# A change to a kernel

A Trainium2 kernel in raw Bass. Each change is traced through the code before it is run; then its result is given, and at the end why.

## The inputs

From the reference program:

~~~python
D_MODEL = 1024
BATCH = 1
SEQ = 256
DEPTH = 2
HEAD_DIM = 64
N_Q_HEADS = 8
N_KV_HEADS = 2
GQA_GROUP = N_Q_HEADS // N_KV_HEADS
ATTN_WIDTH = N_Q_HEADS * HEAD_DIM
KV_WIDTH = N_KV_HEADS * HEAD_DIM
WINDOW = 128
BLOCK = 128
CONV_WIDTH = D_MODEL - ATTN_WIDTH
CONV_KERNEL = 31
IN_PROJ_WIDTH = ATTN_WIDTH + 2 * KV_WIDTH + 2 * CONV_WIDTH
D_FF_DENSE = 2816
N_EXPERTS = 8
TOP_K = 2
D_FF_EXPERT = 3584
N_DENSE = (DEPTH + 1) // 2
N_MOE = DEPTH // 2
NORM_EPS = 1e-6
kernel_name = "hybrid_swa_sink_conformer_moe"
_drawn_inputs = setup_inputs
def setup_inputs(seed: int = 0) -> dict:
    key = jax.random.key(seed)
    ks = jax.random.split(key, 24)
    f32 = jnp.float32
    nrm = lambda k, shape, scale: jax.random.normal(k, shape, f32) * scale
    return {
        "x": nrm(ks[0], (BATCH, SEQ, D_MODEL), 1.0),
        "attn_norm_g": 1.0 + nrm(ks[1], (DEPTH, D_MODEL), 0.02),
        "w_in": nrm(ks[2], (DEPTH, D_MODEL, IN_PROJ_WIDTH), D_MODEL ** -0.5),
        "q_norm_g": 1.0 + nrm(ks[3], (DEPTH, HEAD_DIM), 0.02),
        "k_norm_g": 1.0 + nrm(ks[4], (DEPTH, HEAD_DIM), 0.02),
        "sinks": nrm(ks[5], (DEPTH, N_Q_HEADS), 0.5),
        "conv_w": nrm(ks[6], (DEPTH, CONV_KERNEL, CONV_WIDTH), CONV_KERNEL ** -0.5),
        "conv_b": nrm(ks[7], (DEPTH, CONV_WIDTH), 0.02),
        "conv_ln_g": 1.0 + nrm(ks[8], (DEPTH, CONV_WIDTH), 0.02),
        "conv_ln_b": nrm(ks[9], (DEPTH, CONV_WIDTH), 0.02),
        "w_out": nrm(ks[10], (DEPTH, D_MODEL, D_MODEL), D_MODEL ** -0.5),
        "ffn_norm_g": 1.0 + nrm(ks[11], (DEPTH, D_MODEL), 0.02),
        "dense_w_gate": nrm(ks[12], (N_DENSE, D_MODEL, D_FF_DENSE), D_MODEL ** -0.5),
        "dense_w_up": nrm(ks[13], (N_DENSE, D_MODEL, D_FF_DENSE), D_MODEL ** -0.5),
        "dense_w_down": nrm(ks[14], (N_DENSE, D_FF_DENSE, D_MODEL), D_FF_DENSE ** -0.5),
        "w_router": nrm(ks[15], (N_MOE, D_MODEL, N_EXPERTS), D_MODEL ** -0.5),
        "moe_w_gate": nrm(ks[16], (N_MOE, N_EXPERTS, D_MODEL, D_FF_EXPERT), D_MODEL ** -0.5),
        "moe_w_up": nrm(ks[17], (N_MOE, N_EXPERTS, D_MODEL, D_FF_EXPERT), D_MODEL ** -0.5),
        "moe_w_down": nrm(ks[18], (N_MOE, N_EXPERTS, D_FF_EXPERT, D_MODEL), D_FF_EXPERT ** -0.5),
    }
def setup_inputs(seed=0):
    import zlib
    import numpy as np
    out = dict(_drawn_inputs(seed))
    spreads = {}
    factors = {'q_norm_g': 3.058, 'k_norm_g': 5.324, 'sinks': 2.879}
    for name, (base, spread) in spreads.items():
        noise = np.random.default_rng([zlib.crc32(name.encode()), seed]).standard_normal(out[name].shape)
        drawn = base * np.exp(spread * noise) if base else spread * noise
        out[name] = __import__('jax').numpy.asarray(drawn.astype(out[name].dtype))
    for name, factor in factors.items():
        out[name] = (out[name] * factor).astype(out[name].dtype)
    return out
~~~

## The kernel

This version passes the check below. Parts that the changes do not touch are left out, as marked.

~~~python
from contextlib import ExitStack
import concourse.bass as bass
from concourse import mybir
F32 = mybir.dt.float32
F32R = mybir.dt.float32r
I32 = mybir.dt.int32
ALU = mybir.AluOpType
ACT = mybir.ActivationFunctionType
AX = mybir.AxisListType
P = 128
WINDOW = 128
RAW_RING = 6
PART_RING = 3
SLOT = 2048
TERMS = ((0, 0), (0, 1), (1, 0))
def hybrid_trunk(nc, x, attn_norm_g, w_in, q_norm_g, k_norm_g, sinks, conv_w, conv_b, conv_ln_g,
                 conv_ln_b, w_out, ffn_norm_g, dense_w_gate, dense_w_up, dense_w_down,
                 w_router, moe_w_gate, moe_w_up, moe_w_down, out):
    _, S, D = x.shape
    L, _, IN_W = w_in.shape
    HD = q_norm_g.shape[1]
    NH = sinks.shape[1]
    TAPS, CW = conv_w.shape[1], conv_w.shape[2]
    AW = NH * HD
    KVW = (IN_W - AW - 2 * CW) // 2
    NKV = KVW // HD
    DFF = dense_w_gate.shape[2]
    NE, EFF = moe_w_gate.shape[1], moe_w_gate.shape[3]
    NB = S // P
    KC = D // P
    CC = CW // P
    HP = NH // 2
    PAD = TAPS - 1
    EPS = 1e-6
    NPRM = TAPS + 3
    assert NB == 2 and KC == 8 and CC == 4 and HD == 64 and NKV == 2 and NH == 8 and L == 2
    FRONT_SLOTS = 11
    DG = DFF // 256
    EG = EFF // 512
    S_FRONT = [0, FRONT_SLOTS + 3 * DG]
    S_DENSE = FRONT_SLOTS
    S_MOE = S_FRONT[1] + FRONT_SLOTS
    PAIR = 6 * 2 * EG
    S_OVER = S_MOE + NE * EG * 6
    OVER = 6 * EG
    def at(i, per, const):
        return const if i is None else i * per + const
    with ExitStack() as ctx:
        def sb(name, shape, dt=F32):
            return ctx.enter_context(nc.sbuf_tensor(name, shape, dt))
        def sem(name):
            return ctx.enter_context(nc.semaphore(name))
        raw = sb("raw", [P, RAW_RING, SLOT])
        w_part = [sb("w_high", [P, PART_RING, SLOT], F32R), sb("w_low", [P, PART_RING, SLOT], F32R)]
        xr = sb("xr", [P, NB, D])
        h_td = sb("h_td", [P, NB, D])
        hT = [sb("hT_high", [P, KC, S], F32R), sb("hT_low", [P, KC, S], F32R)]
        cat = [sb("cat_high", [P, KC, S], F32R), sb("cat_low", [P, KC, S], F32R)]
        act_part = [sb("act_high", [P, 2, 512], F32R), sb("act_low", [P, 2, 512], F32R)]
        gnorm = sb("gnorm", [P, 2, D])
        hpad = sb("hpad", [P, CC, PAD + S])
        cacc = sb("cacc", [P, CC, S])
        v_sb = sb("v_sb", [P, NB, KVW])
        sc0 = sb("sc0", [P, NH, P + 1])
        work_a = sb("work_a", [P, 3072])
        work_b = sb("work_b", [P, NH * (2 * P + 1)])
        warm = sb("warm", [P, 2])
        ndist = sb("ndist", [P, 2 * P])
        ident = sb("ident", [P, P])
        ones = sb("ones", [P, P])
        mean_w = sb("mean_w", [P, P])
        tri = sb("tri", [P, P])
        pcol = sb("pcol", [P, L, CC, NPRM])
        qkg = sb("qkg", [P, 2, L])
        sink_b = sb("sink_b", [P, L, NH])
        eps_t = sb("eps_t", [P, 1])
        ss = sb("ss", [P, 4, NB])
        rms = sb("rms", [P, 4, NB])
        rstd = sb("rstd", [P, 4, NB])
        qkss = sb("qkss", [P, NB * (NH + NKV)])
        qkr = sb("qkr", [P, NB * (NH + NKV)])
        mx = sb("mx", [P, NB, NH])
        psums = sb("psums", [P, NB, NH])
        pinv = sb("pinv", [P, NB, NH])
        wr = sb("wr", [P, KC, NE])
        iota_c = sb("iota_c", [P, P])
        base_e = sb("base_e", [P, NE])
        base_ei = sb("base_ei", [P, NE], I32)
        tri8 = sb("tri8", [P, NE, NE])
        lg = sb("lg", [P, NB, NE])
# ... lines 91 to 109 left out
        ps = ctx.enter_context(nc.psum_tensor("ps", [P, 8, 512], F32))
        MAX_OVER = (2 * S) // (P + 1)
        y_dram = nc.dram_tensor("y_slots", ((NE + MAX_OVER) * P, D), F32, kind="Internal").ap()
        zero_r = sb("zero_r", [P, P], F32R)
        CONST_LOADS = 16 * 11
        DVE_CONSTS = 5
        GATHER_AT = 3
        h_flat = h_td[:, :, :].rearrange("p b d -> p (b d)")
        sig = h_flat[:, 0:CC * S].rearrange("p (c t) -> p c t", c=CC)
        q_n = h_flat[:, 0:NB * AW].rearrange("p (b n) -> p b n", b=NB)
        q_sq = h_flat[:, D:D + NB * AW].rearrange("p (b n) -> p b n", b=NB)
# ... lines 121 to 129 left out
        HEAD_COLS = L * CC * NPRM
# ... lines 131 to 163 left out
        glu_done = sem("glu_done")
        conv_dve = sem("conv_dve")
        conv_pool = sem("conv_pool")
        product_done = sem("product_done")
        qk_sq_done = sem("qk_sq_done")
# ... lines 169 to 181 left out
        p_turned = sem("p_turned")
        pT_done = sem("pT_done")
        pv_done = sem("pv_done")
        cat_high_done = sem("cat_high_done")
        cat_low_done = sem("cat_low_done")
        ln_sum = sem("ln_sum")
        ln_step = sem("ln_step")
        ln_sq_done = sem("ln_sq_done")
        ln_sd_done = sem("ln_sd_done")
# ... lines 191 to 228 left out
        VAL, GATE = AW + 2 * KVW, AW + 2 * KVW + CW
        def passes_in_all(eng):
            eng.wait_ge(over_ready, 1)
            return eng.value_load(before_i[0:1, NE:NE + 1], min_val=0, max_val=MAX_OVER)
        def overflow_passes(eng, n_passes, one_pass):
            with eng.If(n_passes > 0):
                with eng.Fori(0, NE) as e:
                    over = eng.value_load(over_i[0:1, bass.ds(e, 1)], min_val=0, max_val=1)
                    with eng.If(over > 0):
                        m = eng.value_load(before_i[0:1, bass.ds(e, 1)], min_val=0, max_val=MAX_OVER - 1)
                        one_pass(e, m)
                eng.sem_inc(passes_ended, 1)
        def head_place(h):
            return h % 2 * (NH // 2) + h // 2
        def raw_slot(s, k):
            return raw[:, s % RAW_RING, :].rearrange("p (k n) -> p k n", k=k)
        def part_slot(part, s, k):
            return w_part[part][:, s % PART_RING, :].rearrange("p (k n) -> p k n", k=k)
        block = ctx.enter_context(nc.Block())
        @block.sync
        def _(sp):
            def load(s, src, k, i=None, per=0):
                if s >= RAW_RING:
                    sp.wait_ge(w_low_done, at(i, per, s - RAW_RING + 1))
                if i is not None:
                    sp.sem_inc(slot_claimed, 1)
                sp.dma_start(raw_slot(s, k), src).then_inc(landed[s % RAW_RING], 16)
            def front(l):
                b = S_FRONT[l]
                for n, col in enumerate((VAL, GATE, 0)):
                    for j in range(2):
                        load(b + 2 * n + j, w_in_v[l, :, 4 * j:4 * j + 4, col:col + 512], 4)
                    if l == 0 and n == 0:
                        constants()
                load(b + 6, w_in_v[l, :, :, AW:AW + 2 * KVW], 8)
                for j in range(4):
                    load(b + 7 + j, w_out_v[l, :, 2 * j:2 * j + 2, :], 2)
            def dense_gate_up(s, col, i=None):
                load(s, dg_v[:, :, bass.ds(col, 256)], 8, i, 6)
                load(s + 1, du_v[:, :, bass.ds(col, 256)], 8, i, 6)
            def dense_down(s, row, i=None):
                load(s, dd_v[:, bass.ds(row, 2), :], 2, i, 6)
            def gate_up(s, e, g, i, per):
                for n, v in enumerate((eg_v, eu_v)):
                    for j in range(2):
                        load(s + 2 * n + j, v[e, :, 4 * j:4 * j + 4, 512 * g:512 * g + 512], 4, i, per)
            def down(s, e, g, i, per):
                for j in range(2):
                    load(s + j, ed_v[e, :, 4 * g + 2 * j:4 * g + 2 * j + 2, :], 2, i, per)
            def expert_steps(s, experts, following, i, per):
                groups = [(e, g) for e in experts for g in range(EG)]
                for n, (e, g) in enumerate(groups):
                    after = groups[n + 1] if n + 1 < len(groups) else following
                    if after is not None:
                        gate_up(s + 6 * n, *after, i, per)
                    down(s + 6 * n + (4 if after is not None else 0), e, g, i, per)
            def bcast(ap):
                return ap.partition_broadcast(P)
            def constants():
                sp.dma_start(prm[0:TAPS, :, :], conv_w.rearrange("l k c -> k l c")).then_inc(consts_loaded, 16)
                for r, v in enumerate((conv_b, conv_ln_g, conv_ln_b)):
                    sp.dma_start(prm[TAPS + r:TAPS + r + 1, :, :], v.rearrange("(o l) c -> o l c", o=1)).then_inc(consts_loaded, 16)
                for r in range(2):
                    for n, g in enumerate((q_norm_g, k_norm_g)):
                        sp.dma_start(head_rows[n * L:(n + 1) * L, r * HD:(r + 1) * HD], g).then_inc(consts_loaded, 16)
                for l in range(L):
                    sp.dma_start(sink_b[:, l, :], bcast(sinks[l])).then_inc(consts_loaded, 16)
                sp.dma_start(wr[:, :, :], w_router.rearrange("o (k p) e -> p (o k) e", p=P)).then_inc(consts_loaded, 16)
# ... lines 297 to 310 left out
            def one_pass(e, m):
                gate_up(S_OVER, e, 0, m, OVER)
                expert_steps(S_OVER + 4, (e,), None, m, OVER)
# ... lines 314 to 322 left out
        def _(pool):
# ... lines 324 to 345 left out
            pool.affine_select(out=ndist[:, :], in_=ndist[:, :], compare_op=ALU.is_ge, fill=-1e30, base=WINDOW - 1 - P,
                               pattern=[[1, 2 * P]], channel_multiplier=-1).then_inc(pool_consts, 1)
            def conv(l):
                for tap in range(1, TAPS):
                    n = TAPS * l + tap
                    pool.wait_ge(product_done, 2 * (n + 1))
                    if tap > 1:
                        pool.wait_ge(conv_pool, n - 1 - l)
                    pool.tensor_tensor(cacc[:, 2:4, :], cacc[:, 2:4, :], products[tap % 4], ALU.add).then_inc(conv_pool, 1)
                pool.wait_ge(conv_pool, (TAPS - 1) * (l + 1))
                pool.dma_start(gnorm[:, 1, :], ffn_norm_g[l].partition_broadcast(P)).then_inc(gain_loaded[1], 16)
            conv(0)
            pool.wait_ge(cat_low_done, 4)
            pool.memset(cacc[:, :, :], 0.0).then_inc(pool_consts, 1)
            pool.wait_ge(pool_consts, 13)
            for m in range(MAX_OVER):
                pool.dma_start(y_dram[(NE + m) * P:(NE + m + 1) * P, :], cacc[:, :, :].rearrange("p c t -> p (c t)")).then_inc(zeros_stored, 16)
            pool.wait_ge(zeros_stored, 16 * MAX_OVER)
            conv(1)
            n_passes = passes_in_all(pool)
            def store(m):
                pool.wait_ge(y_copied, m + 2)
                pool.dma_start(y_dram[bass.ds(m * P, P), :], y_sb).then_inc(y_stored, 16)
                pool.wait_ge(y_stored, (m + 1) * 16)
                pool.sem_inc(y_free, 1)
# ... lines 371 to 382 left out
        def _(act):
            def high(s, i=None, per=0):
                act.wait_ge(landed[s % RAW_RING], at(i, per // RAW_RING * 16, 16 * (s // RAW_RING + 1)))
                if s >= PART_RING:
                    act.wait_ge(w_used, at(i, per, s - PART_RING + 1))
                act.activation(w_part[0][:, s % PART_RING, :], raw[:, s % RAW_RING, :], ACT.Copy).then_inc(w_high_done, 1)
            def norm(q, slots, split=True):
                for b in range(NB):
# ... lines 391 to 395 left out
                    act.wait_ge(sq_done, 2 * q + b + 1)
                    act.activation(rms[:, q, b:b + 1], ss[:, q, b:b + 1], ACT.Sqrt, scale=1.0 / D, bias=eps_t[:, :]).then_inc(rms_done, 1)
                for j in range(KC // 2):
                    if j % 2 == 0 and j // 2 < len(slots):
                        high(slots[j // 2])
                    act.wait_ge(h_turned, 4 * q + j + 1)
                    src = ps[:, j, :].rearrange("p (k t) -> p k t", k=2)
                    if split:
                        act.activation(hT[0][:, 2 * j:2 * j + 2, :], src, ACT.Copy).then_inc(hT_high_done, 1)
                    else:
                        act.activation(hT_plain[:, 2 * j:2 * j + 2, :], src, ACT.Copy).then_inc(hT_plain_done, 1)
            def multiply(l, first, end):
                for tap in range(first, end):
                    if tap > 4:
                        act.wait_ge(conv_pool, (TAPS - 1) * l + tap - 4)
                    for c in range(2, CC):
                        w = pcol[:, l, c, tap:tap + 1]
                        src = hpad[:, c, tap:tap + S]
                        if tap == 0:
                            act.activation(cacc[:, c, :], src, ACT.Identity, scale=w, bias=pcol[:, l, c, TAPS:TAPS + 1]).then_inc(product_done, 1)
                        else:
                            act.activation(products[tap % 4][:, c - 2, :], src, ACT.Copy, scale=w).then_inc(product_done, 1)
            def load_table(function):
                act.activation(warm[:, 0:1], eps_t[:, :], function)
            def front(l):
                b = S_FRONT[l]
                if l == 0:
                    norm(0, (0, 1))
                    high(2)
                else:
                    norm(2, (b + 2,))
                high(b + 3)
                high(b + 4)
                high(b + 5)
                act.wait_ge(w_used, b + 4)
                act.activation(sig, ps[:, 6:8, :].rearrange("p a (c t) -> p (a c) t", c=2), ACT.Sigmoid).then_inc(sig_done, 1)
                high(b + 6)
                act.wait_ge(glu_done, l + 1)
                if l == 0:
                    act.wait_ge(prm_ready, 3)
                else:
                    act.wait_ge(zeros_stored, 16 * MAX_OVER)
                multiply(l, 0, 5)
                high(b + 7)
                act.wait_ge(w_used, b + 6)
                act.activation(q_sq, ps[:, 0:2, :], ACT.Square).then_inc(qk_sq_done, 1)
                multiply(l, 5, 8)
                load_table(ACT.Sqrt)
                act.wait_ge(w_used, b + 7)
                kv = ps[:, 2, :].rearrange("p (b n) -> p b n", b=NB)
                act.activation(k_sq, kv[:, :, 0:KVW], ACT.Square).then_inc(qk_sq_done, 1)
                act.wait_ge(qk_ss_done, 2 * l + 2)
                act.activation(qkr[:, :], qkss[:, :], ACT.Sqrt, scale=1.0 / HD, bias=eps_t[:, :]).then_inc(qk_rms_done, 1)
                multiply(l, 8, 10)
                multiply(l, 10, 11)
# ... lines 451 to 453 left out
                multiply(l, 11, 12)
                act.wait_ge(qk_turned, 2 * l + 2)
                act.activation(qT[:, :, :], ps[:, 4:6, :].rearrange("p a (j t) -> p (a j) t", j=2), ACT.Copy, scale=qkg[:, 0, l:l + 1]).then_inc(qkT_done, 1)
                multiply(l, 12, 16)
                high(b + 8)
                multiply(l, 16, 21)
                load_table(ACT.Exp)
                for t in range(NB):
                    if t:
                        multiply(l, 21, 28)
                    act.wait_ge(max_done, NB * l + t + 1)
                    for h in range(NH):
                        act.activation(scores[t][:, h, :], scores[t][:, h, :], ACT.Exp, bias=mx[:, t, h:h + 1],
                                       accum_out=psums[:, t, h:h + 1]).then_inc(exp_done, 1)
                for m in range(3):
                    act.wait_ge(p_turned, 3 * l + m + 1)
                    bank = (4, 0, 2)[m]
                    act.activation(pT[:, m, :, :], ps[:, bank:bank + 2, :].rearrange("p a (h q) -> p (a h) q", h=4), ACT.Copy).then_inc(pT_done, 1)
                    if m == 0:
                        multiply(l, 28, TAPS)
                for t in range(NB):
                    act.wait_ge(pv_done, NB * l + t + 1)
                    act.activation(cat[0][:, 0:HP, t * P:(t + 1) * P], ps[:, 6 + t, :].rearrange("p (j q) -> p j q", j=HP), ACT.Copy).then_inc(cat_high_done, 1)
                high(b + 9)
                load_table(ACT.Sqrt)
                act.wait_ge(ln_step, 2 * l + 1)
                act.activation(ln_sq, cacc[:, :, :], ACT.Square).then_inc(ln_sq_done, 1)
                act.wait_ge(ln_sum, 2 * l + 2)
                act.activation(ln_sd, ps[:, 1, 0:S], ACT.Sqrt, bias=eps_t[:, :]).then_inc(ln_sd_done, 1)
                high(b + 10)
                load_table(ACT.Silu)
                act.wait_ge(ln_step, 2 * l + 2)
                for c in range(CC):
                    act.activation(cacc[:, c, :], cacc[:, c, :], ACT.Silu, scale=pcol[:, l, c, TAPS + 1:TAPS + 2],
                                   bias=pcol[:, l, c, TAPS + 2:TAPS + 3]).then_inc(silu_c, 1)
                    if c % 2:
                        act.wait_ge(silu_c, CC * l + c + 1)
                        act.activation(cat[0][:, CC + c - 1:CC + c + 1, :], cacc[:, c - 1:c + 1, :], ACT.Copy).then_inc(cat_high_done, 1)
                load_table(ACT.Sqrt)
            def gather_high(i, per, e):
                for j in range(2):
                    act.wait_ge(gathered, at(i, 2 * per, 2 * e + j + 1))
                    act.activation(xg[0][:, 4 * j:4 * j + 4, e % 2, :], ps[:, (3, 6)[j], :].rearrange("p (k c) -> p k c", k=4), ACT.Copy).then_inc(xg_high_done, 1)
            def expert_steps(s, n, e, experts, following, i, pers):
                per_s, per_n, per_e = pers
                for k in range(experts * EG):
                    last = k == experts * EG - 1 and not following
                    t = s + 6 * k
                    if not last:
                        high(t + 2, i, per_s)
                    act.wait_ge(act_turned, at(i, per_n, n + k + 1))
                    act.activation(act_part[0][:, k % 2, :], ps[:, 2, :], ACT.Copy).then_inc(act_high_done, 1)
                    if not last:
                        high(t + 3, i, per_s)
                        act.wait_ge(w_used, at(i, per_s, t + 2))
                        act.activation(silu_t, ps[:, 0, :], ACT.Silu).then_inc(silu_done, 1)
                        high(t + 4, i, per_s)
                        high(t + 5, i, per_s)
                        if k % EG == GATHER_AT and (k // EG + 1 < experts or following):
                            gather_high(i, per_e, e + k // EG + 1)
                        high(t + 6, i, per_s)
                        high(t + 7, i, per_s)
                    if k % EG == EG - 1:
# ... lines 517 to 527 left out
            act.wait_ge(w_used, b + 1)
            act.activation(silu_t, ps[:, 0, :], ACT.Silu).then_inc(silu_done, 1)
            high(b + 3)
            act.wait_ge(prod_done, 1)
            act.activation(act_part[0][:, 0, :], prod_t, ACT.Copy).then_inc(act_high_done, 1)
            high(b + 4)
            with act.Fori(0, (DG - 1) // 2) as i:
                for u in range(2):
                    t = b + 2 + 3 * u
                    act.wait_ge(w_used, at(i, 6, t + 1))
                    act.activation(silu_t, ps[:, 2 * (1 - u), :], ACT.Silu).then_inc(silu_done, 1)
                    high(t + 3, i, 6)
                    high(t + 4, i, 6)
# ... lines 541 to 547 left out
            act.wait_ge(zdiff_done, 1)
            act.activation(zt[:, :], zt[:, :], ACT.Exp).then_inc(z_done, 1)
            gather_high(None, 0, 0)
            high(S_MOE + 3)
            n_passes = passes_in_all(act)
            act.wait_ge(w_used, S_MOE + 2)
            act.activation(silu_t, ps[:, 0, :], ACT.Silu).then_inc(silu_done, 1)
            high(S_MOE + 4)
            high(S_MOE + 5)
# ... lines 557 to 559 left out
            def one_pass(e, m):
                for j in range(3):
                    high(S_OVER + j, m, OVER)
                gather_high(m, 1, NE)
                high(S_OVER + 3, m, OVER)
                act.wait_ge(w_used, at(m, OVER, S_OVER + 2))
                act.activation(silu_t, ps[:, 0, :], ACT.Silu).then_inc(silu_done, 1)
                high(S_OVER + 4, m, OVER)
                high(S_OVER + 5, m, OVER)
                expert_steps(S_OVER + 4, NE * EG, NE, 1, False, m, (OVER, EG, 1))
            overflow_passes(act, n_passes, one_pass)
        @block.vector
        def _(dve):
            steps = [0]
            def link(ins):
                steps[0] += 1
                ins.then_inc(dve_step, 1)
                dve.wait_ge(dve_step, steps[0])
            def low(s, i=None, per=0):
                dve.wait_ge(w_high_done, at(i, per, s + 1))
                r, q = s % RAW_RING, s % PART_RING
                dve.tensor_tensor(w_part[1][:, q, :], raw[:, r, :], w_part[0][:, q, :], ALU.subtract).then_inc(w_low_done, 1)
            def norm(q, slots, split=True):
                if q > 0:
# ... lines 584 to 595 left out
                if split:
                    for j in range(KC // 2):
# ... lines 598 to 600 left out
                        dve.tensor_tensor(hT[1][:, 2 * j:2 * j + 2, :], ps[:, j, :].rearrange("p (k t) -> p k t", k=2),
                                          hT[0][:, 2 * j:2 * j + 2, :], ALU.subtract).then_inc(hT_low_done, 1)
                if q > 0:
                    for slot in slots:
                        low(slot)
            def conv(l, first, end):
                for tap in range(first, end):
                    for c in range(2):
                        n = 2 * (TAPS * l + tap) + c
                        w = pcol[:, l, c, tap:tap + 1]
                        src = hpad[:, c, tap:tap + S]
                        if tap == 0:
                            dve.tensor_scalar(cacc[:, c, :], src, w, pcol[:, l, c, TAPS:TAPS + 1],
                                              ALU.mult, ALU.add).then_inc(conv_dve, 1)
                        else:
                            dve.wait_ge(conv_dve, n - 1)
                            dve.scalar_tensor_tensor(out=cacc[:, c, :], in0=src, scalar=w, in1=cacc[:, c, :],
                                                     op0=ALU.mult, op1=ALU.add).then_inc(conv_dve, 1)
            def bias_and_max(l, t):
                n = P * (t + 1)
                dve.wait_ge(pool_consts, 12)
                dve.wait_ge(scored, NB * l + t + 1)
                banks = ps[:, 0:4, :] if t else ps[:, 6:8, :]
                raw_s = banks.rearrange("p a (h s) -> p (a h) s", s=n)
                for h in range(NH):
                    dve.scalar_tensor_tensor(out=scores[t][:, h, 0:n], in0=ndist[:, 2 * P - n:2 * P], scalar=2.0 ** (-8.0 * (h + 1) / NH),
                                             in1=raw_s[:, head_place(h), :], op0=ALU.mult, op1=ALU.add).then_inc(biased, 1)
                dve.tensor_copy(scores[t][:, :, n], sink_b[:, l, :]).then_inc(biased, 1)
                dve.wait_ge(biased, (NH + 1) * (NB * l + t + 1))
                link(dve.tensor_reduce(mx[:, t, :], scores[t], AX.X, ALU.max))
                dve.tensor_scalar(mx[:, t, :], mx[:, t, :], -1.0, None, ALU.mult).then_inc(max_done, 1)
            def normalise(l, t):
                n = P * (t + 1)
                dve.wait_ge(exp_done, NH * (NB * l + t + 1))
                link(dve.reciprocal(pinv[:, t, :], psums[:, t, :]))
                dve.tensor_tensor(scores[t][:, :, 0:n], scores[t][:, :, 0:n],
                                  pinv[:, t, :].unsqueeze(2).to_broadcast([P, NH, n]), ALU.mult).then_inc(probs_done, 1)
            def front(l):
                b = S_FRONT[l]
# ... lines 640 to 652 left out
                    dve.tensor_copy(pcol[:, :, :, :].rearrange("p l c n -> p (l c n)"), ps[:, 3, 0:HEAD_COLS]).then_inc(prm_ready, 1)
                    dve.tensor_scalar(qkg[:, 0, :], ps[:, 3, HEAD_COLS:HEAD_COLS + L], HD ** -0.5, None, ALU.mult).then_inc(prm_ready, 1)
                    dve.tensor_copy(qkg[:, 1, :], ps[:, 3, HEAD_COLS + L:HEAD_COLS + 2 * L]).then_inc(prm_ready, 1)
                    dve.wait_ge(prm_ready, 3)
                else:
                    dve.wait_ge(zeros_stored, 16 * MAX_OVER)
                conv(l, 0, 5)
                dve.wait_ge(qk_sq_done, 2 * l + 1)
                dve.tensor_reduce(qkss[:, 0:NB * NH], q_sq.rearrange("p b (h d) -> p (b h) d", d=HD), AX.X, ALU.add).then_inc(qk_ss_done, 1)
                conv(l, 5, 7)
                dve.wait_ge(qk_sq_done, 2 * l + 2)
                dve.tensor_reduce(qkss[:, NB * NH:], k_sq.rearrange("p b (h d) -> p (b h) d", d=HD), AX.X, ALU.add).then_inc(qk_ss_done, 1)
                dve.wait_ge(qk_rms_done, l + 1)
                link(dve.reciprocal(qkr[:, :], qkr[:, :]))
                kr = qkr[:, NB * NH:].rearrange("p (b g) -> p b g", b=NB).unsqueeze(3).to_broadcast([P, NB, NKV, HD])
                k_ps = ps[:, 2, :].rearrange("p (b m d) -> p b m d", b=NB, d=HD)[:, :, 0:NKV, :]
                for r in range(2):
                    dve.tensor_tensor(kdup[:, :, :, r, :], k_ps, kr, ALU.mult).then_inc(qk_ready, 1)
                q3 = q_n.rearrange("p b (h d) -> p (b h) d", d=HD)
                dve.tensor_tensor(q3, ps[:, 0:2, :].rearrange("p b (h d) -> p (b h) d", d=HD),
                                  qkr[:, 0:NB * NH].unsqueeze(2).to_broadcast([P, NB * NH, HD]), ALU.mult).then_inc(qk_ready, 1)
                conv(l, 7, 16)
                bias_and_max(l, 0)
                conv(l, 16, 20)
                normalise(l, 0)
                bias_and_max(l, 1)
                conv(l, 20, 24)
                normalise(l, 1)
                conv(l, 24, TAPS)
                for t in range(NB):
                    if t:
                        low(b + 7)
                    dve.wait_ge(cat_high_done, 4 * l + t + 1)
                    dve.tensor_tensor(cat[1][:, 0:HP, t * P:(t + 1) * P], ps[:, 6 + t, :].rearrange("p (j q) -> p j q", j=HP),
                                      cat[0][:, 0:HP, t * P:(t + 1) * P], ALU.subtract).then_inc(cat_low_done, 1)
                dve.wait_ge(ln_sum, 2 * l + 1)
                dve.tensor_tensor(cacc[:, :, :], cacc[:, :, :], ps[:, 0, 0:S].unsqueeze(1).to_broadcast([P, CC, S]), ALU.subtract).then_inc(ln_step, 1)
                low(b + 8)
                low(b + 9)
                dve.wait_ge(ln_sd_done, l + 1)
                link(dve.reciprocal(ln_r, ln_sd))
                dve.tensor_tensor(cacc[:, :, :], cacc[:, :, :], ln_r.unsqueeze(1).to_broadcast([P, CC, S]), ALU.mult).then_inc(ln_step, 1)
                low(b + 10)
                for c in range(0, CC, 2):
                    dve.wait_ge(cat_high_done, 4 * l + 3 + c // 2)
                    dve.tensor_tensor(cat[1][:, CC + c:CC + c + 2, :], cacc[:, c:c + 2, :], cat[0][:, CC + c:CC + c + 2, :], ALU.subtract).then_inc(cat_low_done, 1)
            def route():
                dve.wait_ge(routed, 1)
                link(dve.tensor_copy(lg[:, :, :], ps[:, 4, 0:NB * NE].rearrange("p (b e) -> p b e", b=NB)))
                mine = lg[:, :, :].unsqueeze(3).to_broadcast([P, NB, NE, NE])
                other = lg[:, :, :].unsqueeze(2).to_broadcast([P, NB, NE, NE])
                dve.tensor_tensor(cmp_a[:, :, :, :], other, mine, ALU.is_gt)
                link(dve.tensor_tensor(cmp_b[:, :, :, :], other, mine, ALU.is_equal))
                link(dve.tensor_tensor(cmp_b[:, :, :, :], cmp_b[:, :, :, :], tri8[:, :, :].unsqueeze(1).to_broadcast([P, NB, NE, NE]), ALU.mult))
                link(dve.tensor_tensor(cmp_a[:, :, :, :], cmp_a[:, :, :, :], cmp_b[:, :, :, :], ALU.add))
                link(dve.tensor_reduce(rank[:, :, :], cmp_a[:, :, :, :], AX.X, ALU.add))
                link(dve.tensor_scalar(sel[:, :, :], rank[:, :, :], 2.0, None, ALU.is_lt))
                dve.sem_inc(sel_done, 1)
                for r in range(2):
                    link(dve.tensor_scalar(selr[:, r], rank[:, :, :], float(r), None, ALU.is_equal))
                for r in range(2):
                    link(dve.tensor_tensor(tmp8[:, r], selr[:, r], lg[:, :, :], ALU.mult))
                link(dve.tensor_reduce(top_l[:, :, :], tmp8[:, :, :, :], AX.X, ALU.add))
                dve.tensor_tensor(zt[:, :], top_l[:, 1], top_l[:, 0], ALU.subtract).then_inc(zdiff_done, 1)
                dve.wait_ge(counted, 1)
                link(dve.tensor_copy(pos[:, :, :], ps[:, 5, 0:NB * NE].rearrange("p (b e) -> p b e", b=NB)))
                link(dve.scalar_tensor_tensor(out=possel[:, :, :], in0=pos[:, :, :], scalar=1.0, in1=sel[:, :, :], op0=ALU.add, op1=ALU.mult))
                link(dve.tensor_scalar(possel[:, :, :], possel[:, :, :], -1.0, None, ALU.add))
                for e0, e1 in ((0, 1), (1, NE)):
                    for b in range(NB):
                        dve.tensor_tensor(onehot[:, b, e0:e1], iota_c[:, :].unsqueeze(1).to_broadcast([P, e1 - e0, P]),
                                          possel[:, b, e0:e1].unsqueeze(2).to_broadcast([P, e1 - e0, P]), ALU.is_equal).then_inc(onehot_done, 1)
            def place():
                link(dve.tensor_scalar(over_f[:, :], ps[:, 5, NB * NE:(NB + 1) * NE], float(P), None, ALU.is_gt))
                link(dve.tensor_copy(over_i[:, :], over_f[:, :]))
                link(dve.tensor_tensor(cmp_a[:, 0], tri8[:, :, :], over_f[:, :].unsqueeze(1).to_broadcast([P, NE, NE]), ALU.mult))
                link(dve.tensor_reduce(before_f[:, 0:NE], cmp_a[:, 0], AX.X, ALU.add))
                link(dve.tensor_reduce(before_f[:, NE:NE + 1], over_f[:, :], AX.X, ALU.add))
                dve.tensor_copy(before_i[:, :], before_f[:, :]).then_inc(over_ready, 1)
                link(dve.tensor_scalar(row_d[:, :], before_f[:, 0:NE], float(P), float(P * (NE - 1)), ALU.mult, ALU.add))
                link(dve.tensor_tensor(row_d[:, :], row_d[:, :], base_e[:, :], ALU.subtract))
                for b in range(NB):
                    link(dve.scalar_tensor_tensor(out=rank[:, b], in0=pos[:, b], scalar=float(P), in1=row_d[:, :], op0=ALU.is_ge, op1=ALU.mult))
# ... lines 736 to 745 left out
            def gather_low(i, per, e):
                for j in range(2):
                    dve.wait_ge(xg_high_done, at(i, 2 * per, 2 * e + j + 1))
                    dst = xg[1][:, 4 * j:4 * j + 4, e % 2, :]
                    dve.tensor_tensor(dst, ps[:, (3, 6)[j], :].rearrange("p (k c) -> p k c", k=4),
                                      xg[0][:, 4 * j:4 * j + 4, e % 2, :], ALU.subtract).then_inc(xg_low_done, 1)
            def expert_steps(s, n, e, experts, following, i, pers):
                per_s, per_n, per_e = pers
                for k in range(experts * EG):
# ... lines 755 to 758 left out
                    dve.wait_ge(act_high_done, at(i, per_n, DG + n + k + 1))
                    dve.tensor_tensor(act_part[1][:, k % 2, :], ps[:, 2, :], act_part[0][:, k % 2, :], ALU.subtract).then_inc(act_low_done, 1)
                    if last:
                        continue
# ... lines 763 to 771 left out
                    low(t + 7, i, per_s)
            dve.memset(eps_t[:, :], EPS).then_inc(dve_consts, 1)
            dve.memset(ones[:, :], 1.0).then_inc(dve_consts, 1)
            dve.memset(mean_w[:, :], 1.0 / CW).then_inc(dve_consts, 1)
            dve.memset(hpad[:, :, 0:PAD], 0.0).then_inc(dve_consts, 1)
            dve.memset(zero_r[:, :].bitcast(F32), 0.0).then_inc(dve_consts, 1)
# ... lines 778 to 785 left out
            dve.wait_ge(act_high_done, 1)
            dve.tensor_tensor(act_part[1][:, 0, :], prod_t, act_part[0][:, 0, :], ALU.subtract).then_inc(act_low_done, 1)
            low(b + 4)
            with dve.Fori(0, (DG - 1) // 2) as i:
                for u in range(2):
# ... lines 791 to 797 left out
                    dve.wait_ge(act_high_done, at(i, 2, u + 2))
                    dve.tensor_tensor(act_part[1][:, 1 - u, :], prod_t, act_part[0][:, 1 - u, :], ALU.subtract).then_inc(act_low_done, 1)
                    low(t + 5, i, 6)
            front(1)
# ... lines 802 to 817 left out
            def one_pass(e, m):
                dve.tensor_scalar(pos[:, :, :], possel[:, :, :], -float(P), None, ALU.add).then_inc(shifted, 1)
                dve.wait_ge(shifted, m + 1)
                for b in range(NB):
                    dve.tensor_tensor(onehot[:, b], iota_c[:, :].unsqueeze(1).to_broadcast([P, NE, P]),
                                      pos[:, b, :].unsqueeze(2).to_broadcast([P, NE, P]), ALU.is_equal).then_inc(onehot_done, 1)
                for j in range(3):
                    low(S_OVER + j, m, OVER)
# ... lines 826 to 842 left out
        def _(pe):
            def mm(out_, lhsT, rhs, start, stop=False):
                return pe.matmul(out_, lhsT, rhs, start=start, stop=stop, skip_group_check=True)
            def terms(out_, tokens, tidx, weights, widx, start, stop, weights_move=True):
                for n, (a, w) in enumerate(TERMS):
                    x_ = tokens[a][tidx]
                    w_ = weights[w][widx]
                    lhsT, rhs = (x_, w_) if weights_move else (w_, x_)
                    last = mm(out_, lhsT, rhs, start and n == 0, stop and n == 2)
                return last
            def slot(s, k, i=None, per=0):
                pe.wait_ge(w_low_done, at(i, per, s + 1))
                return [part_slot(0, s, k), part_slot(1, s, k)]
            def order(last_slot):
                return [(0, 0), (0, 1), (1, 0), (1, 1)] if last_slot else [(0, 0), (1, 0), (0, 1), (1, 1)]
            def norm_turn(q):
                for b in range(NB):
                    pe.wait_ge(h_done, 2 * q + b + 1)
                    for k in range(KC):
                        last = pe.transpose(ps[:, k // 2, (k % 2) * S + b * P:(k % 2) * S + (b + 1) * P],
                                            h_td[:, b, k * P:(k + 1) * P], ident[:, :])
                        if b == 1 and k % 2:
                            last.then_inc(h_turned, 1)
            def front(l):
                b = S_FRONT[l]
                norm_turn(2 * l)
                for m in range(2):
                    for j in range(2):
                        w = slot(b + 2 * m + j, 4)
                        if m == 0:
                            pe.wait_ge(hT_low_done, 8 * l + 2 * j + 2)
                        for c in range(CC):
                            o = ps[:, 4 + 2 * m + c // 2, (c % 2) * S:(c % 2 + 1) * S]
                            for k in range(4):
# ... lines 877 to 879 left out
                if l == 0:
                    pe.wait_ge(consts_loaded, CONST_LOADS)
                    for m in range(L):
                        for c in range(CC):
                            o = (m * CC + c) * NPRM
                            pe.transpose(ps[:, 3, o:o + NPRM], prm[:, m, c * P:(c + 1) * P], ident[0:NPRM, 0:NPRM])
                    pe.transpose(ps[:, 3, HEAD_COLS:HEAD_COLS + 2 * L], head_rows, ident[0:2 * L, 0:2 * L]).then_inc(prm_turned, 1)
# ... lines 887 to 906 left out
                pe.wait_ge(qk_ready, 3 * l + 3)
                pe.wait_ge(glu_done, l + 1)
                for t in range(NB):
                    for j in range(HP):
                        last = pe.transpose(ps[:, 4 + j // 2, (j % 2) * S + t * P:(j % 2) * S + (t + 1) * P], q_n[:, t, j * P:(j + 1) * P], ident[:, :])
                last.then_inc(qk_turned, 1)
                pe.wait_ge(qkT_done, 2 * l + 2)
                pe.wait_ge(v_done, l + 1)
                for t in range(NB):
                    n = P * (t + 1)
                    per_bank = 512 // n
                    for h in range(NH):
                        r, m = h % 2, head_place(h)
                        o = ps[:, (0 if t else 6) + m // per_bank, (m % per_bank) * n:(m % per_bank + 1) * n]
                        last = mm(o, qT[r * HD:(r + 1) * HD, h // 2, t * P:(t + 1) * P], kT[r * HD:(r + 1) * HD, h // (NH // NKV), 0:n], True, True)
                    last.then_inc(scored, 1)
                for m, (t, kb, bank) in enumerate(((0, 0, 4), (1, 0, 0), (1, 1, 2))):
                    pe.wait_ge(probs_done, NB * l + t + 1)
                    for h in range(NH):
                        last = pe.transpose(ps[:, bank + h // 4, (h % 4) * P:(h % 4 + 1) * P], scores[t][:, h, kb * P:(kb + 1) * P], ident[:, :])
                    last.then_inc(p_turned, 1)
                    if m == 1:
                        continue
                    pe.wait_ge(pT_done, 3 * l + (1, 3)[t])
                    for g in range(NKV):
                        for r in range(2):
                            h0 = g * (NH // NKV) + r
                            o = ps[r * HD:(r + 1) * HD, 6 + t, 2 * g * P:(2 * g + 2) * P]
                            for kb in range(t + 1):
                                last = mm(o, v_sb[:, kb, g * HD:(g + 1) * HD], pT[:, t + kb, h0:h0 + 3:2, :], kb == 0, kb == t)
                    last.then_inc(pv_done, 1)
                def project(j):
                    w = slot(b + 7 + j, 2)
                    for t, k in order(j == 3):
                        for hf in range(2):
                            last = terms(ps[:, 4 + 2 * t + hf, :], cat, (slice(None), 2 * j + k, slice(t * P, (t + 1) * P)), w, (slice(None), k, slice(hf * 512, (hf + 1) * 512)),
                                         j == 0 and k == 0, j == 3 and k == 1)
                        if j == 3 and (t, k) == (0, 1):
                            last.then_inc(block0_projected, 1)
                    last.then_inc(w_used, 1)
                pe.wait_ge(conv_dve, 2 * TAPS * (l + 1))
                pe.wait_ge(conv_pool, (TAPS - 1) * (l + 1))
                for c in range(CC):
                    last = mm(ps[:, 0, 0:S], mean_w[:, :], cacc[:, c, :], c == 0, c == CC - 1)
                last.then_inc(ln_sum, 1)
                pe.wait_ge(cat_low_done, 4 * l + 2)
                project(0)
                pe.wait_ge(ln_sq_done, l + 1)
                for c in range(CC):
                    last = mm(ps[:, 1, 0:S], mean_w[:, :], ln_sq[:, c, :], c == 0, c == CC - 1)
                last.then_inc(ln_sum, 1)
                project(1)
                pe.wait_ge(cat_low_done, 4 * l + 3)
                project(2)
                pe.wait_ge(cat_low_done, 4 * l + 4)
                project(3)
            def dense_gate_up(s, u, i=None):
                for m in range(2):
                    w = slot(s + m, 8, i, 6)
                    for f in range(2):
                        for k in range(KC):
                            last = terms(ps[:, 2 * u + m, f * S:(f + 1) * S], hT, (slice(None), k, slice(None)), w, (slice(None), k, slice(f * P, (f + 1) * P)),
                                         f == 0 and k == 0, k == KC - 1, weights_move=False)
                    last.then_inc(w_used, 1)
            def dense_down(s, u, start, stop, i=None):
                w = slot(s, 2, i, 6)
                a = [t[:, u, :].rearrange("p (f t) -> p f t", f=2) for t in act_part]
                for t, f in order(stop):
                    for hf in range(2):
                        last = terms(ps[:, 4 + 2 * t + hf, :], a, (slice(None), f, slice(t * P, (t + 1) * P)), w, (slice(None), f, slice(hf * 512, (hf + 1) * 512)),
                                     start and f == 0, stop and f == 1)
                    if stop and (t, f) == (0, 1):
                        last.then_inc(block0_projected, 1)
                last.then_inc(w_used, 1)
            def gather(i, per, e, e_reg):
                for j in range(2):
                    for k in range(4):
                        for b in range(NB):
                            last = mm(ps[:, (3, 6)[j], k * P:(k + 1) * P], h_td[:, b, (4 * j + k) * P:(4 * j + k + 1) * P],
                                      onehot[:, b, e_reg, :], k == 0 and b == 0, b == 1)
                    last.then_inc(gathered, 1)
            def gate_up(s, r, i, per):
                for m in range(2):
                    for j in range(2):
                        w = slot(s + 2 * m + j, 4, i, per)
                        for k in range(4):
                            last = terms(ps[:, m, :], xg, (slice(None), 4 * j + k, r, slice(None)), w, (slice(None), k, slice(None)),
                                         j == 0 and k == 0, j == 1 and k == 3)
                        last.then_inc(w_used, 1)
            def turn_act():
                for f in range(4):
                    last = pe.transpose(ps[:, 2, f * P:(f + 1) * P], prod_t[:, f * P:(f + 1) * P], ident[:, :])
                last.then_inc(act_turned, 1)
# ... lines 1000 to 1034 left out
            for bank in range(4, 8):
                mm(ps[:, bank, 0:P], zero_r[:, :], zero_r[:, :], True)
            with pe.Fori(0, (DG - 1) // 2) as i:
                for u in range(2):
# ... lines 1039 to 1046 left out
            for k in range(KC):
                if k % 2 == 0:
                    pe.wait_ge(hT_plain_done, k // 2 + 1)
                for t in range(NB):
                    last = mm(ps[:, 4, t * NE:(t + 1) * NE], hT_plain[:, k, t * P:(t + 1) * P], wr[:, k, :], k == 0 and t == 0, k == KC - 1)
            last.then_inc(routed, 1)
            pe.wait_ge(sel_done, 1)
            pe.wait_ge(pool_consts, 12)
            mm(ps[:, 5, 0:NE], tri[:, :], sel[:, 0, :], True, True)
            mm(ps[:, 5, NE:2 * NE], tri[:, :], sel[:, 1, :], False)
            mm(ps[:, 5, NE:2 * NE], ones[:, :], sel[:, 0, :], False, True)
            mm(ps[:, 5, 2 * NE:3 * NE], ones[:, :], sel[:, 0, :], False)
            mm(ps[:, 5, 2 * NE:3 * NE], ones[:, :], sel[:, 1, :], False, True).then_inc(counted, 1)
            pe.wait_ge(onehot_done, 2)
            gather(None, 0, 0, 0)
# ... lines 1062 to 1070 left out
            def one_pass(e, m):
                pe.wait_ge(onehot_done, at(m, 2, 6))
                gather(m, 1, NE, e)
                pe.wait_ge(silu_done, at(m, EG, DG + NE * EG))
                pe.wait_ge(prod_done, at(m, EG, DG + NE * EG))
                pe.wait_ge(xg_low_done, at(m, 2, 2 * (NE + 1)))
                gate_up(S_OVER, 0, m, OVER)
                pe.wait_ge(prod_done, at(m, EG, DG + NE * EG + 1))
                turn_act()
                expert_steps(S_OVER + 4, NE * EG, NE, 1, False, m, (OVER, EG, 1), None)
            overflow_passes(pe, n_passes, one_pass)
_INS = ["x", "attn_norm_g", "w_in", "q_norm_g", "k_norm_g", "sinks", "conv_w", "conv_b", "conv_ln_g", "conv_ln_b", "w_out",
        "ffn_norm_g", "dense_w_gate", "dense_w_up", "dense_w_down", "w_router", "moe_w_gate", "moe_w_up", "moe_w_down"]
def kernel(**inputs):
# ... lines 1085 to 1089 left out
    for name in _INS:
        a = np.ascontiguousarray(inputs[name])
        arrays[f"in_{name}"] = a
        args.append(nc.dram_tensor(f"in_{name}", a.shape, mybir.dt.from_np(a.dtype), kind="ExternalInput").ap())
    args.append(nc.dram_tensor("out", inputs["x"].shape, F32, kind="ExternalOutput").ap())
# ... lines 1095 to 1098 left out
~~~

## The check

Each version is built for the chip and then run in the instruction-level simulator with its race detector on. The run must end, and the outputs must be finite and agree with the reference within bounds. A version can fail by a data race, a semaphore race, a deadlock, NaN or inf, wrong values, a read of memory that it has not written, or a refusal by the build. The simulator fills memory that was never written with NaN and refuses most reads of bytes that still belong to an earlier tile. The race detector takes semaphore waits and drains, with what follows from them, as order. Queue order serves between TensorE's matmuls and transposes, except in the row-tile case below; on another engine it does not order a compute instruction's write after an earlier compute instruction's read, whatever the distance. It also counts as data races, when nothing orders them, two engines on one PSUM bank and 32-partition quadrant, reads included; two matmuls from different row tiles of one tiling mode into one bank and quadrant; and two Pool instructions in which different Q7 cores both read or both write the same 16 partitions, the cores being counted from each operand's start partition. A wait on an engine's compute instruction covers its earlier compute instructions. Most reads of SBUF or PSUM bytes last written under another tensor's name are refused, padding included.

## Change 1, to the kernel above

~~~diff
--- before.py
+++ after.py
@@ -474,13 +474,12 @@
                 for t in range(NB):
                     act.wait_ge(pv_done, NB * l + t + 1)
                     act.activation(cat[0][:, 0:HP, t * P:(t + 1) * P], ps[:, 6 + t, :].rearrange("p (j q) -> p j q", j=HP), ACT.Copy).then_inc(cat_high_done, 1)
-                high(b + 9)
-                load_table(ACT.Sqrt)
                 act.wait_ge(ln_step, 2 * l + 1)
                 act.activation(ln_sq, cacc[:, :, :], ACT.Square).then_inc(ln_sq_done, 1)
+                load_table(ACT.Sqrt)
                 act.wait_ge(ln_sum, 2 * l + 2)
                 act.activation(ln_sd, ps[:, 1, 0:S], ACT.Sqrt, bias=eps_t[:, :]).then_inc(ln_sd_done, 1)
-                high(b + 10)
+                high(b + 9)
                 load_table(ACT.Silu)
                 act.wait_ge(ln_step, 2 * l + 2)
                 for c in range(CC):
@@ -490,6 +489,7 @@
                         act.wait_ge(silu_c, CC * l + c + 1)
                         act.activation(cat[0][:, CC + c - 1:CC + c + 1, :], cacc[:, c - 1:c + 1, :], ACT.Copy).then_inc(cat_high_done, 1)
                 load_table(ACT.Sqrt)
+                high(b + 10)
             def gather_high(i, per, e):
                 for j in range(2):
                     act.wait_ge(gathered, at(i, 2 * per, 2 * e + j + 1))
@@ -673,29 +673,29 @@
                                   qkr[:, 0:NB * NH].unsqueeze(2).to_broadcast([P, NB * NH, HD]), ALU.mult).then_inc(qk_ready, 1)
                 conv(l, 7, 16)
                 bias_and_max(l, 0)
-                conv(l, 16, 20)
+                conv(l, 16, 24)
                 normalise(l, 0)
                 bias_and_max(l, 1)
-                conv(l, 20, 24)
+                conv(l, 24, 29)
                 normalise(l, 1)
-                conv(l, 24, TAPS)
+                conv(l, 29, TAPS)
+                low(b + 7)
                 for t in range(NB):
                     if t:
-                        low(b + 7)
+                        dve.wait_ge(ln_sum, 2 * l + 1)
+                        dve.tensor_tensor(cacc[:, :, :], cacc[:, :, :], ps[:, 0, 0:S].unsqueeze(1).to_broadcast([P, CC, S]), ALU.subtract).then_inc(ln_step, 1)
                     dve.wait_ge(cat_high_done, 4 * l + t + 1)
                     dve.tensor_tensor(cat[1][:, 0:HP, t * P:(t + 1) * P], ps[:, 6 + t, :].rearrange("p (j q) -> p j q", j=HP),
                                       cat[0][:, 0:HP, t * P:(t + 1) * P], ALU.subtract).then_inc(cat_low_done, 1)
-                dve.wait_ge(ln_sum, 2 * l + 1)
-                dve.tensor_tensor(cacc[:, :, :], cacc[:, :, :], ps[:, 0, 0:S].unsqueeze(1).to_broadcast([P, CC, S]), ALU.subtract).then_inc(ln_step, 1)
                 low(b + 8)
-                low(b + 9)
                 dve.wait_ge(ln_sd_done, l + 1)
                 link(dve.reciprocal(ln_r, ln_sd))
                 dve.tensor_tensor(cacc[:, :, :], cacc[:, :, :], ln_r.unsqueeze(1).to_broadcast([P, CC, S]), ALU.mult).then_inc(ln_step, 1)
-                low(b + 10)
+                low(b + 9)
                 for c in range(0, CC, 2):
                     dve.wait_ge(cat_high_done, 4 * l + 3 + c // 2)
                     dve.tensor_tensor(cat[1][:, CC + c:CC + c + 2, :], cacc[:, c:c + 2, :], cat[0][:, CC + c:CC + c + 2, :], ALU.subtract).then_inc(cat_low_done, 1)
+                low(b + 10)
             def route():
                 dve.wait_ge(routed, 1)
                 link(dve.tensor_copy(lg[:, :, :], ps[:, 4, 0:NB * NE].rearrange("p (b e) -> p b e", b=NB)))
@@ -927,6 +927,13 @@
                     last.then_inc(p_turned, 1)
                     if m == 1:
                         continue
+                    if m == 2:
+                        pe.wait_ge(pT_done, 3 * l + 2)
+                    pe.wait_ge(conv_dve, 2 * TAPS * (l + 1))
+                    pe.wait_ge(conv_pool, (TAPS - 1) * (l + 1))
+                    for c in range(CC):
+                        last = mm(ps[:, 0, 0:S], mean_w[:, :], cacc[:, c, :], c == 0, c == CC - 1)
+                    last.then_inc(ln_sum, 1)
                     pe.wait_ge(pT_done, 3 * l + (1, 3)[t])
                     for g in range(NKV):
                         for r in range(2):
@@ -944,17 +951,12 @@
                         if j == 3 and (t, k) == (0, 1):
                             last.then_inc(block0_projected, 1)
                     last.then_inc(w_used, 1)
-                pe.wait_ge(conv_dve, 2 * TAPS * (l + 1))
-                pe.wait_ge(conv_pool, (TAPS - 1) * (l + 1))
-                for c in range(CC):
-                    last = mm(ps[:, 0, 0:S], mean_w[:, :], cacc[:, c, :], c == 0, c == CC - 1)
-                last.then_inc(ln_sum, 1)
-                pe.wait_ge(cat_low_done, 4 * l + 2)
-                project(0)
                 pe.wait_ge(ln_sq_done, l + 1)
                 for c in range(CC):
                     last = mm(ps[:, 1, 0:S], mean_w[:, :], ln_sq[:, c, :], c == 0, c == CC - 1)
                 last.then_inc(ln_sum, 1)
+                pe.wait_ge(cat_low_done, 4 * l + 2)
+                project(0)
                 project(1)
                 pe.wait_ge(cat_low_done, 4 * l + 3)
                 project(2)
~~~

### Trace

1. The diff in order.
- ACT `front`: `high(b + 9)` and the Sqrt table load move. `ln_sq` (Square of `cacc`) now comes first, then the table load, the wait on `ln_sum` and `ln_sd` from bank 1. `high(b + 9)` follows `ln_sd`, and `high(b + 10)` ends the block.
- DVE `front`: conv splits become 7-16, 16-24, 24-29, 29-31. `low(b + 7)` comes before the t loop, and the mean subtraction (`cacc`, bank 0, `ln_step`) sits at t=1 before the second cat low. `low(b + 9)` and `low(b + 10)` move later.
- PE, m loop: an added `pT_done` wait for m == 2, then the two conv waits, four mean matmuls into `ps[:, 0, 0:S]` and an increment of `ln_sum`.
- PE after `project`'s definition: the old mean block is removed, and the `ln_sq` mean into bank 1 now precedes `project(0)`.

2. ACT weight slots. `high(b + 9)` waits `w_used >= b + 7`, met once slot b+6 is used, before attention. `high(b + 10)` waits `w_used >= b + 8`, met by `project(0)`. That needs `low(b + 7)`, `cat_low_done >= 4l + 2` and the `ln_sq` mean, none of which needs `high(b + 10)`. On DVE, `low(b + 9)` waits `w_high_done >= b + 10`; `high(b + 9)` follows only `ln_sd`, which ACT reaches. `low(b + 8)` needs `high(b + 8)`, issued after `multiply(l, 12, 16)`. `low(b + 10)` follows the last cat lows, and ACT issues `high(b + 10)` without waiting on it. No cycle here.

3. DVE conv splits. Taps 0-4, 5-6, 7-15, 16-23, 24-28, 29-30 cover all 31 once, so `conv_dve` still reaches 62 per layer. `normalise(l, 0)` moves behind four more taps and still needs only `exp_done >= 8` at l=0.

4. PE at m=0, l=0. It waits `probs_done >= 1`, transposes into banks 4-5 and raises `p_turned` to 1. Since m is not 1, no `continue`. Then come `pe.wait_ge(conv_dve, 62)` and `pe.wait_ge(conv_pool, 30)`. Can these deadlock, with PE stopped before m=1? DVE's last taps follow `normalise(l, 1)`, which needs `exp_done >= 16`. ACT does exp t=1 before any pT work, and that needs `max_done >= 2`, which rests on `scored >= 2`, already raised. Pool's last adds need products through tap 30. ACT's `multiply(l, 28, TAPS)` follows pT m=0, which needs only `p_turned >= 1`. Both waits are met, so this is no deadlock.

5. The m=0 mean writes bank 0, where t=1 raw scores lay in banks 0-3. DVE's reads of them in `bias_and_max(l, 1)` precede conv taps 24-30, and `conv_dve >= 62` covers them. The write is ordered. `last.then_inc(ln_sum, 1)` makes `ln_sum` 1.

6. Does the mean block run only once per layer? The line `if m == 2:` holds only `pe.wait_ge(pT_done, 3 * l + 2)`. The conv waits, the matmuls and the increment stand one level out. Trips:
- m=0: mean runs, `ln_sum` = 1, then PV for t=0 raises `pv_done` to 1.
- m=1: waits `probs_done >= 2`, transposes heads 0-3 into bank 0 and 4-7 into bank 1, `p_turned` = 2, `continue`. The first mean is overwritten.
- m=2: transposes into banks 2-3, `p_turned` = 3, waits `pT_done >= 2` (ACT has read banks 0-1), runs the mean again, `ln_sum` = 2.
- after the loop: the `ln_sq` mean into bank 1, `ln_sum` = 3.
Layer 0 thus makes three increments where the waits `2 * l + 1` and `2 * l + 2` allow for two.

7. DVE's subtraction at l=0 is guarded by `dve.wait_ge(ln_sum, 2 * l + 1)`, which is 1, met by the m=0 mean. It reads `ps[:, 0, 0:S]` and writes all of `cacc`. Is the m=2 mean ordered before it by another route? DVE has first waited `cat_high_done >= 1`. ACT's first cat high follows `p_turned >= 3` and `pv_done >= 1`. In PE's stream the `p_turned` = 3 increment is on the m=2 transposes, ahead of the second mean, and `pv_done` = 1 is older. No link reaches the second mean matmuls. DVE may therefore rewrite `cacc` and read bank 0 while PE reads `cacc` and writes bank 0, unordered. The m=1 transposes, by contrast, are ordered before DVE's read through `p_turned`.

8. The `ln_sq` side. ACT waits `ln_step >= 1`, writes `ln_sq`, then waits `ln_sum >= 2`. The m=2 mean alone meets this. The bank 1 mean runs only after `pe.wait_ge(ln_sq_done, 1)` and is the third increment. ACT's `activation(ln_sd, ps[:, 1, 0:S], ACT.Sqrt, ...)` is issued after a wait that does not cover it, so ACT reads bank 1 while PE writes the same bytes on the same quadrants. The Trainium skill's PSUM page says TensorE writing and ScalarE reading one bank and quadrant must be guarded, and that the hardware neither arbitrates nor stalls. Here nothing orders the pair.

9. Would the value be right if this were not caught? Bank 1 could still hold transposed probabilities from m=1, so `ln_sd` would be wrong though finite. At l=1 `ln_sum` starts at 3, so DVE's wait for 3 is already met before that layer's mean, and ACT's wait for 4 is met by its first mean. The drift worsens.

10. Is it a semaphore race? All `ln_sum` increments come from PE matmuls, which the TensorE page says complete in program order. Each threshold is met by one definite increment, merely the wrong one. The fault is in the memory accesses.

11. Remaining places. After the intended order, `project(0)` writes banks 4-7. Its `cat_low_done >= 4l + 2` wait still covers DVE's reads of banks 6-7, and ACT's reads precede through `cat_high_done`. `ln_sq`'s write by ACT follows `ln_step`, which follows DVE's `cacc` update. These close.

12. Forecast. The double mean block is certain on every schedule: in layer 0, DVE's subtraction and PE's second mean share `cacc` and bank 0 unordered, and ACT's `ln_sd` read and PE's `ln_sq` mean share bank 1 unordered. No deadlock precedes them. Wrong values would be the consequence behind them, so a data race is expected first.

Verdict before the run: it fails with a data race (chance of passing: 3 in 100).

### Result

The version failed with a data race.

~~~text
PsumBankConflict: PSUM bank conflict (core 0): DVE READ(ps) and the earlier PE WRITE(ps) both use PSUM bank 0, partitions 0-31, and nothing orders them: the earlier instruction is PE instruction #377 and engine DVE is only synchronized with PE instructions through #373.
Prior Instruction I-5499 :  PE Matmult out=[dt.float32@ps_set:[[4096, 128], [1, 256]]] in=[dt.float32@cacc_set+768:[[1024, 128], [1, 256]], dt.float32@mean_w_set:[[128, 128], [1, 128]]] start_tensor_calc=False stop_tensor_calc=True tile_size=(128, 128) tile_position=(0, 0)  update:S[ln_sum]++1
Current Instruction I-3655 : DVE TensorTensor wait:S[ln_sum]>=1 out=[dt.float32@cacc_set:[[1024, 128], [1, 1024]]] in=[dt.float32@cacc_set:[[1024, 128], [1, 1024]], dt.float32@ps_set:[[4096, 128], [0, 4], [1, 256]]] op=AluOpType.subtract  update:S[ln_step]++1
~~~

## Trying a fix

Steps 6 and 7: PE #377, reading `cacc_set+768` with `ln_sum`++, is the second mean's last matmul; DVE's `ln_sum>=1` subtraction is ordered only through #373. One mean per layer, after `pT_done >= 3 * l + 2`, also cures step 8's count, so the block belongs under `if m == 2:`.

~~~diff
--- before.py
+++ after.py
@@ -930,9 +930,9 @@
                     if m == 2:
                         pe.wait_ge(pT_done, 3 * l + 2)
-                    pe.wait_ge(conv_dve, 2 * TAPS * (l + 1))
-                    pe.wait_ge(conv_pool, (TAPS - 1) * (l + 1))
-                    for c in range(CC):
-                        last = mm(ps[:, 0, 0:S], mean_w[:, :], cacc[:, c, :], c == 0, c == CC - 1)
-                    last.then_inc(ln_sum, 1)
+                        pe.wait_ge(conv_dve, 2 * TAPS * (l + 1))
+                        pe.wait_ge(conv_pool, (TAPS - 1) * (l + 1))
+                        for c in range(CC):
+                            last = mm(ps[:, 0, 0:S], mean_w[:, :], cacc[:, c, :], c == 0, c == CC - 1)
+                        last.then_inc(ln_sum, 1)
                     pe.wait_ge(pT_done, 3 * l + (1, 3)[t])
                     for g in range(NKV):
~~~

Each layer now raises `ln_sum` twice: the mean in bank 0, then the squares in bank 1, so `2 * l + 1` and `2 * l + 2` cover the right matmuls. The mean follows ACT's reads of banks 0 and 1 through `pT_done`. DVE's last taps and ACT's `multiply(l, 28, TAPS)` need nothing from PE after it, so no cycle forms. The remaining risk is an alias of `ln_sq` or `ln_sd` in lines left out. Chance of passing: 91 in 100.

The patched version failed with a data race.

~~~text
RaceCondition: Single-core race (core 0)
WRITE(warm) without proper synchronization with prior op WRITE(warm) which is Activation instruction #111, but this WRITE is only synchronized with Activation instructions through #110.
Prior Instruction I-1868 : ACT Activation out=[dt.float32@warm_set:[[2, 128], [1, 1]]] in=[dt.float32@eps_t_set:[[1, 128], [1, 1]], 0, 1, 0] func=ActivationFunctionType.Sqrt 
Current Instruction I-1874 : ACT Activation out=[dt.float32@warm_set:[[2, 128], [1, 1]]] in=[dt.float32@eps_t_set:[[1, 128], [1, 1]], 0, 1, 0] func=ActivationFunctionType.Silu 
~~~

### A second try, on top of the first

The first fault is gone: no bank 0 message remains, and a fault it hid shows. ACT's Silu load writes `warm` after the Sqrt load, #111, while ACT is synchronised with itself only through #110, the `ln_sq` Square. The change moved `load_table(ACT.Sqrt)` behind that Square. PE's `ln_sq_done` wait, which reaches ACT through `ln_sum`, therefore no longer covers the load, and `high(b + 9)` waits on nothing later of ACT's. Queue order does not serve on ACT. One repair is a completion at or after #111, waited for before Silu. `ln_sd` follows the load, so `act.wait_ge(ln_sd_done, l + 1)` covers it and keeps the changed order. The closing Sqrt load follows `silu_c` waits, which cover the Silu load, so that place needs nothing.

~~~diff
--- before.py
+++ after.py
@@ -481,4 +481,5 @@
                 act.activation(ln_sd, ps[:, 1, 0:S], ACT.Sqrt, bias=eps_t[:, :]).then_inc(ln_sd_done, 1)
                 high(b + 9)
+                act.wait_ge(ln_sd_done, l + 1)
                 load_table(ACT.Silu)
                 act.wait_ge(ln_step, 2 * l + 2)
~~~

`ln_sd` raises `ln_sd_done` once a layer and stands before the wait on ACT, so the threshold `l + 1` is always reached and no deadlock arises. Its completion covers the earlier Sqrt load, which orders the two writes of `warm` in both layers. No count changes. What remains is a hazard among other moved lines in a left-out alias, or in layer 1, which an earlier stop may have hidden. Chance of passing: 90 in 100.

The patched version passed the check.

The pass confirms that both reported pairs are gone; the version was not run on a chip. The first patch cures the bank fault. The second orders the `warm` writes and gives up only that the Silu load may be issued before `ln_sd` completes. That load could instead follow `act.wait_ge(ln_step, 2 * l + 2)`, which DVE raises after its own `ln_sd_done` wait. The first forecast's "remaining risk" was not the alias it named.

## Why change 1 failed

The deciding rule, in the message and the Trainium skill's PSUM page, is that two engines on one bank and quadrant need an order. In the first kernel the mean ran once, after the m loop, so its increment could only come from the one bank 0 mean.

The second fault's rule is the check's: on ACT, queue order does not order two writes of the same bytes; a wait or an explicit drain must cover the earlier one. In the first kernel the Sqrt load stood ahead of the Square, whose completion PE waited for before the mean of squares.

A chip is exposed to the first fault too: the page reports a collision error and wrong read data on overlap. Whether these accesses overlap in time was not tested. The second fault is different: no printed line reads `warm`, so as far as the printed lines show, the order of its two writes decides no value. The second patch adds a real order, but in those lines only the check needs it.

The trace in hindsight. The forecast was right. Step 6 decided it, and step 7 then found the reported pair. The trace missed the writes of `warm`, which the first repair uncovered: step 1 lists the move of the Sqrt load, and no later step asks which wait still covers it. Step 4's claim that the m=0 waits do not deadlock was borne out only so far that the run got past them; the patched version no longer has those waits at m=0. Step 8's second fault was not reached by the first message. The patched version does not have it: there the second increment is the `ln_sq` mean itself, and the check passed.

To carry over. When a block with a semaphore increment is moved into a loop, check its indentation against the new guard and count its increments over all trips. Then compare the total with every threshold that waits on that semaphore. When an instruction without an increment is moved behind one that has it, ask which wait still covers its write, scratch tiles such as `warm` included.
